# Projection stage: the first weight tiles of each projection pass are loaded earlier, with the raw weight buffers and their load semaphores moved to an outer scope

A Trainium2 kernel in raw Bass, reviewed for correctness before it was run.

## The reference

~~~python
import jax
import jax.numpy as jnp
from jax import lax
import numpy as np
D_MODEL = 1024
BATCH = 1
SEQ = 2048
DEPTH = 1
DEC_BATCH = 8
DEC_SEQ = 8
PAST_LEN = 2048
PAGE_SIZE = 128
HEAD_DIM = 64
A_HEADS = 6
A_WIDTH = A_HEADS * HEAD_DIM
DILATED = ((128, 1), (512, 4), (2048, 16))
MAX_WINDOW = 2048
BAND_BLOCK = 128
LRU_BLOCKS = 6
LRU_BLOCK_DIM = 64
LRU_WIDTH = LRU_BLOCKS * LRU_BLOCK_DIM
CONV_W = 4
LRU_C = 8.0
C_HEADS = 6
C_KDIM = 128
C_VDIM = 64
C_KWIDTH = C_HEADS * C_KDIM
C_VWIDTH = C_HEADS * C_VDIM
C_CHUNK = 64
MIX_WIDTH = A_WIDTH + LRU_WIDTH + C_VWIDTH
SPLIT_SIZES = (A_WIDTH, A_WIDTH, A_WIDTH, A_WIDTH, LRU_WIDTH, LRU_WIDTH, C_KWIDTH, C_KWIDTH, C_VWIDTH, C_VWIDTH)
IN_WIDTH = sum(SPLIT_SIZES)
RMS_EPS = 1e-6
kernel_name = 'hybrid_dilated_rglru_hgrn2_step'
def rmsnorm(x, g):
    xf = x.astype(jnp.float32)
    y = xf * lax.rsqrt(jnp.mean(xf * xf, axis=-1, keepdims=True) + RMS_EPS)
    return (y * g.astype(jnp.float32)).astype(x.dtype)
def split_columns(z):
    parts, start = [], 0
    for size in SPLIT_SIZES:
        parts.append(z[..., start:start + size])
        start += size
    return parts
def dilated_branch_prompt(q, k, v, window, dilation):
    b, s, h, dh = q.shape
    n_back = window // dilation
    m = s // dilation
    nb = -(-m // BAND_BLOCK)
    mp = nb * BAND_BLOCK
    def to_blocks(t):
        t = t.reshape(b, m, dilation, h, dh).transpose(0, 2, 1, 3, 4)
        t = jnp.pad(t, ((0, 0), (0, 0), (0, mp - m), (0, 0), (0, 0)))
        return t.reshape(b, dilation, nb, BAND_BLOCK, h, dh)
    def band(t):
        prev = jnp.pad(t, ((0, 0), (0, 0), (1, 0), (0, 0), (0, 0), (0, 0)))[:, :, :-1]
        return jnp.concatenate([prev, t], axis=3)
    qb = to_blocks(q)
    kband = band(to_blocks(k))
    vband = band(to_blocks(v))
    scores = jnp.einsum('brnqhd,brnkhd->brnhqk', qb, kband,
                        preferred_element_type=jnp.float32) * (dh ** -0.5)
    qi = jnp.arange(BAND_BLOCK)[:, None]
    ki = jnp.arange(2 * BAND_BLOCK)[None, :]
    dist = BAND_BLOCK + qi - ki
    blk = jnp.arange(nb)[:, None, None]
    valid = (dist >= 0) & (dist <= n_back) & ((blk > 0) | (ki >= BAND_BLOCK))
    scores = jnp.where(valid[:, None], scores, -jnp.inf)
    mx = jnp.max(scores, axis=-1, keepdims=True)
    p = jnp.exp(scores - mx)
    l = jnp.sum(p, axis=-1, keepdims=True)
    o = jnp.einsum('brnhqk,brnkhd->brnqhd', p, vband.astype(jnp.float32)) / jnp.swapaxes(l, 3, 4)
    lse = jnp.swapaxes((mx + jnp.log(l))[..., 0], 3, 4)
    def from_blocks(t):
        t = t.reshape(b, dilation, mp, *t.shape[4:])[:, :, :m]
        t = jnp.moveaxis(t, 1, 2)
        return t.reshape(b, s, *t.shape[3:])
    return from_blocks(o), from_blocks(lse)
def dilated_branch_sample(q, k_all, v_all, window, dilation, n_buf):
    t_len, dh = q.shape[1], q.shape[-1]
    n_back = window // dilation
    idx = n_buf + jnp.arange(t_len)[:, None] - dilation * jnp.arange(n_back + 1)[None, :]
    valid = idx >= 0
    idx = jnp.maximum(idx, 0)
    kg = jnp.take(k_all, idx, axis=1)
    vg = jnp.take(v_all, idx, axis=1)
    scores = jnp.einsum('bthd,btnhd->bthn', q, kg, preferred_element_type=jnp.float32) * (dh ** -0.5)
    scores = jnp.where(valid[:, None, :], scores, -jnp.inf)
    mx = jnp.max(scores, axis=-1, keepdims=True)
    p = jnp.exp(scores - mx)
    l = jnp.sum(p, axis=-1, keepdims=True)
    o = jnp.einsum('bthn,btnhd->bthd', p, vg.astype(jnp.float32)) / l
    return o, (mx + jnp.log(l))[..., 0]
def combine_by_denominator(branches):
    outs = jnp.stack([o for o, _ in branches], axis=0)
    lses = jnp.stack([l for _, l in branches], axis=0)
    wts = jax.nn.softmax(lses, axis=0)
    return jnp.sum(wts[..., None] * outs, axis=0)
def causal_conv(x_pad, conv_w, conv_b):
    s = x_pad.shape[1] - (CONV_W - 1)
    out = conv_b
    for j in range(CONV_W):
        out = out + x_pad[:, j:j + s] * conv_w[j]
    return out
def rg_lru(xc, h0, w_a, b_a, w_x, b_x, lam):
    bsz, s, _ = xc.shape
    xb = xc.reshape(bsz, s, LRU_BLOCKS, LRU_BLOCK_DIM)
    r = jax.nn.sigmoid(jnp.einsum('bshi,hij->bshj', xb, w_a).reshape(bsz, s, LRU_WIDTH).astype(jnp.float32)
                       + b_a.astype(jnp.float32))
    i = jax.nn.sigmoid(jnp.einsum('bshi,hij->bshj', xb, w_x).reshape(bsz, s, LRU_WIDTH).astype(jnp.float32)
                       + b_x.astype(jnp.float32))
    log_a = -LRU_C * r * jax.nn.softplus(-lam.astype(jnp.float32))
    a = jnp.exp(log_a)
    u = jnp.sqrt(-jnp.expm1(2.0 * log_a)) * (i * xc.astype(jnp.float32))
    def combine(e1, e2):
        a1, b1 = e1
        a2, b2 = e2
        return a1 * a2, a2 * b1 + b2
    a_cum, u_cum = lax.associative_scan(combine, (a, u), axis=1)
    h = a_cum * h0.astype(jnp.float32)[:, None] + u_cum
    return h, h[:, -1]
def hgrn2(q, k, v, logf, s0):
    bsz, s = q.shape[:2]
    L = min(C_CHUNK, s)
    nc = -(-s // L)
    pad = nc * L - s
    def chunks(t):
        t = jnp.pad(t, ((0, 0), (0, pad), (0, 0), (0, 0)))
        return t.reshape(bsz, nc, L, *t.shape[2:]).transpose(1, 0, 3, 2, 4)
    qc, kc, vc, fc = chunks(q), chunks(k), chunks(v), chunks(logf)
    causal = jnp.tril(jnp.ones((L, L), dtype=bool))
    def step(state, inp):
        qt, kt, vt, ft = inp
        bcum = jnp.cumsum(ft, axis=2)
        o_inter = jnp.einsum('bhld,bhdv->bhlv', qt * jnp.exp(bcum), state)
        diff = bcum[:, :, :, None, :] - bcum[:, :, None, :, :]
        decay = jnp.exp(jnp.where(causal[:, :, None], diff, -jnp.inf))
        attn = jnp.einsum('bhtd,bhtsd,bhsd->bhts', qt, decay, kt)
        o = o_inter + jnp.einsum('bhts,bhsv->bhtv', attn, vt)
        blast = bcum[:, :, -1:]
        new_state = (jnp.exp(blast[:, :, 0])[..., None] * state
                     + jnp.einsum('bhsd,bhsv->bhdv', kt * jnp.exp(blast - bcum), vt))
        return new_state, o
    s_fin, o = lax.scan(step, s0.astype(jnp.float32), (qc, kc, vc, fc))
    o = o.transpose(1, 0, 3, 2, 4).reshape(bsz, nc * L, C_HEADS, C_VDIM)[:, :s]
    return o, s_fin
def hybrid_layer(x, kv_buf, conv_buf, h0, s0, lb, norm_g, w_in, conv_w, conv_b,
                 w_a, b_a, w_x, b_x, lam, c_norm_g, w_out):
    bsz, s, _ = x.shape
    h = rmsnorm(x, norm_g)
    z = h @ w_in
    qa, ka, va, ga, xb, gb, qc, fc, ic, gc = split_columns(z)
    qa = qa.reshape(bsz, s, A_HEADS, HEAD_DIM)
    ka = ka.reshape(bsz, s, A_HEADS, HEAD_DIM)
    va = va.reshape(bsz, s, A_HEADS, HEAD_DIM)
    if kv_buf is None:
        branches = [dilated_branch_prompt(qa, ka, va, w, r) for (w, r) in DILATED]
        keep = min(MAX_WINDOW, s)
        k_state, v_state = ka[:, s - keep:], va[:, s - keep:]
    else:
        k_buf, v_buf = kv_buf
        n_buf = k_buf.shape[1]
        k_all = jnp.concatenate([k_buf.astype(ka.dtype), ka], axis=1)
        v_all = jnp.concatenate([v_buf.astype(va.dtype), va], axis=1)
        branches = [dilated_branch_sample(qa, k_all, v_all, w, r, n_buf) for (w, r) in DILATED]
        k_state, v_state = ka, va
    o_a = combine_by_denominator(branches).reshape(bsz, s, A_WIDTH) * jax.nn.silu(ga.astype(jnp.float32))
    x_pad = jnp.concatenate([conv_buf.astype(xb.dtype), xb], axis=1)
    xc = causal_conv(x_pad, conv_w, conv_b)
    hb, h_last = rg_lru(xc, h0, w_a, b_a, w_x, b_x, lam)
    o_b = hb * jax.nn.silu(gb.astype(jnp.float32))
    conv_state = x_pad[:, -(CONV_W - 1):]
    q = jax.nn.silu(qc.astype(jnp.float32)).reshape(bsz, s, C_HEADS, C_KDIM) * (C_KDIM ** -0.5)
    lbh = lb.reshape(C_HEADS, C_KDIM)
    g = lbh + (1.0 - lbh) * jax.nn.sigmoid(fc.astype(jnp.float32)).reshape(bsz, s, C_HEADS, C_KDIM)
    v = ic.astype(jnp.float32).reshape(bsz, s, C_HEADS, C_VDIM)
    oc, s_fin = hgrn2(q, 1.0 - g, v, jnp.log(g), s0)
    oc = oc * lax.rsqrt(jnp.mean(oc * oc, axis=-1, keepdims=True) + RMS_EPS)
    oc = (oc * c_norm_g.astype(jnp.float32).reshape(C_HEADS, C_VDIM)).reshape(bsz, s, C_VWIDTH)
    o_c = oc * jax.nn.silu(gc.astype(jnp.float32))
    mixed = jnp.concatenate([o_a, o_b, o_c], axis=-1).astype(x.dtype)
    y = x + mixed @ w_out
    return y, (k_state, v_state, conv_state, h_last, s_fin)
def setup_inputs(seed: int = 0) -> dict:
    key = jax.random.key(seed)
    ks = jax.random.split(key, 20)
    f32 = jnp.float32
    w_buf = min(MAX_WINDOW, PAST_LEN)
    nrm = lambda k, shape: jax.random.normal(k, shape, dtype=f32)
    return {
        'x_prompt': nrm(ks[0], (BATCH, SEQ, D_MODEL)),
        'x_sample': nrm(ks[1], (DEC_BATCH, DEC_SEQ, D_MODEL)),
        'cache_k_win': nrm(ks[2], (DEPTH, DEC_BATCH, w_buf, A_HEADS, HEAD_DIM)),
        'cache_v_win': nrm(ks[3], (DEPTH, DEC_BATCH, w_buf, A_HEADS, HEAD_DIM)),
        'state_conv': 0.5 * nrm(ks[4], (DEPTH, DEC_BATCH, CONV_W - 1, LRU_WIDTH)),
        'state_lru': 0.5 * nrm(ks[5], (DEPTH, DEC_BATCH, LRU_WIDTH)),
        'state_hgrn': 0.3 * nrm(ks[6], (DEPTH, DEC_BATCH, C_HEADS, C_KDIM, C_VDIM)),
        'norm_g': 1.0 + 0.02 * nrm(ks[7], (DEPTH, D_MODEL)),
        'w_in': nrm(ks[8], (DEPTH, D_MODEL, IN_WIDTH)) * D_MODEL ** -0.5,
        'conv_w': nrm(ks[9], (DEPTH, CONV_W, LRU_WIDTH)) * CONV_W ** -0.5,
        'conv_b': 0.01 * nrm(ks[10], (DEPTH, LRU_WIDTH)),
        'lru_w_a': nrm(ks[11], (DEPTH, LRU_BLOCKS, LRU_BLOCK_DIM, LRU_BLOCK_DIM)) * LRU_BLOCK_DIM ** -0.5,
        'lru_b_a': 0.01 * nrm(ks[12], (DEPTH, LRU_WIDTH)),
        'lru_w_x': nrm(ks[13], (DEPTH, LRU_BLOCKS, LRU_BLOCK_DIM, LRU_BLOCK_DIM)) * LRU_BLOCK_DIM ** -0.5,
        'lru_b_x': 0.01 * nrm(ks[14], (DEPTH, LRU_WIDTH)),
        'lru_lambda': jax.random.uniform(ks[15], (DEPTH, LRU_WIDTH), dtype=f32, minval=4.3, maxval=9.0),
        'hgrn_lb_logits': 0.1 * nrm(ks[16], (DEPTH, C_KWIDTH)),
        'hgrn_norm_g': 1.0 + 0.02 * nrm(ks[17], (DEPTH, C_VWIDTH)),
        'w_out': nrm(ks[18], (DEPTH, MIX_WIDTH, D_MODEL)) * MIX_WIDTH ** -0.5,
        'final_norm_g': 1.0 + 0.02 * nrm(ks[19], (D_MODEL,)),
    }
def reference(x_prompt, x_sample, cache_k_win, cache_v_win, state_conv, state_lru, state_hgrn,
              norm_g, w_in, conv_w, conv_b, lru_w_a, lru_b_a, lru_w_x, lru_b_x, lru_lambda,
              hgrn_lb_logits, hgrn_norm_g, w_out, final_norm_g):
    lb_w = jax.nn.softmax(hgrn_lb_logits.astype(jnp.float32), axis=0)
    lb_all = jnp.cumsum(lb_w, axis=0) - lb_w[0]
    bp = x_prompt.shape[0]
    xp, xs = x_prompt, x_sample
    sp, ss = [], []
    for l in range(DEPTH):
        lw = (norm_g[l], w_in[l], conv_w[l], conv_b[l], lru_w_a[l], lru_b_a[l], lru_w_x[l], lru_b_x[l],
              lru_lambda[l], hgrn_norm_g[l], w_out[l])
        xp, st_p = hybrid_layer(
            xp, None,
            jnp.zeros((bp, CONV_W - 1, LRU_WIDTH), dtype=xp.dtype),
            jnp.zeros((bp, LRU_WIDTH), dtype=jnp.float32),
            jnp.zeros((bp, C_HEADS, C_KDIM, C_VDIM), dtype=jnp.float32),
            lb_all[l], *lw)
        xs, st_s = hybrid_layer(
            xs, (cache_k_win[l], cache_v_win[l]), state_conv[l], state_lru[l], state_hgrn[l],
            lb_all[l], *lw)
        sp.append(st_p)
        ss.append(st_s)
    y_prompt = rmsnorm(xp, final_norm_g)
    y_sample = rmsnorm(xs, final_norm_g)
    k_win_prompt = jnp.stack([t[0] for t in sp])
    v_win_prompt = jnp.stack([t[1] for t in sp])
    k_win_sample = jnp.stack([t[0] for t in ss])
    v_win_sample = jnp.stack([t[1] for t in ss])
    conv_prompt = jnp.stack([t[2] for t in sp])
    conv_sample = jnp.stack([t[2] for t in ss])
    lru_prompt = jnp.stack([t[3] for t in sp])
    lru_sample = jnp.stack([t[3] for t in ss])
    hgrn_prompt = jnp.stack([t[4] for t in sp])
    hgrn_sample = jnp.stack([t[4] for t in ss])
    return (y_prompt, y_sample, k_win_prompt, v_win_prompt, k_win_sample, v_win_sample,
            conv_prompt, conv_sample, lru_prompt, lru_sample, hgrn_prompt, hgrn_sample)
_drawn_inputs = setup_inputs
def setup_inputs(seed=0):
    import zlib
    import numpy as np
    out = dict(_drawn_inputs(seed))
    spreads = {}
    factors = {'state_hgrn': 4.867,
     'lru_b_a': 21.791,
     'lru_b_x': 23.594,
     'hgrn_norm_g': 25.771,
     'final_norm_g': 8.0,
     'cache_k_win': 6.073,
     'cache_v_win': 4.733}
    for name, (base, spread) in spreads.items():
        noise = np.random.default_rng([zlib.crc32(name.encode()), seed]).standard_normal(out[name].shape)
        drawn = base * np.exp(spread * noise) if base else spread * noise
        out[name] = jnp.asarray(drawn.astype(out[name].dtype))
    for name, factor in factors.items():
        out[name] = (out[name] * factor).astype(out[name].dtype)
    return out
~~~

## The kernel before

This version passed the check below.

Parts that the change does not touch are left out, as marked.

~~~python
from contextlib import ExitStack, contextmanager
import numpy as np
import concourse.bass as bass
from concourse import mybir
F32 = mybir.dt.float32
F32R = mybir.dt.float32r
I32 = mybir.dt.int32
ALU = mybir.AluOpType
ACT = mybir.ActivationFunctionType
AX_X = mybir.AxisListType.X
P = 128
D = 1024
KD = D // P
SEQ = 2048
NB, NT = 8, 8
NS = NB * NT
T = SEQ + NS
NTILE = SEQ // P
EPS = 1e-6
HD = 64
NH = 6
AW = NH * HD
WIN = 2048
IN_W = 4608
GROUPS = [(g * 512, 512) for g in range(SEQ // 512)] + [(SEQ, NS)]
NF = 24
ZQ, ZK, ZXB, ZGB, ZQC, ZFC = 0, 3, 6, 9, 12, 18
TW = 192
NTG = 10
TK, TV, TGA, TIC, TGC = 0, 384, 768, 1152, 1536
TCOLS = NTG * TW
NEG = -1.0e30
BASE = 1
DILATED = ((128, 1), (512, 4), (2048, 16))
SCALE = HD ** -0.5
def mm3(nc, out, w_hi, w_lo, m_hi, m_lo, start, stop):
    nc.tensor.matmul(out, w_hi, m_hi, start=start, stop=False)
    nc.tensor.matmul(out, w_hi, m_lo, start=False, stop=False)
    return nc.tensor.matmul(out, w_lo, m_hi, start=False, stop=stop)
def hold(eng, sem):
    eng.sem_inc(sem, 1)
class Chain:
    def __init__(self, eng, sem, base=0):
        self.eng, self.sem, self.n, self.base = eng, sem, 0, base
    def mark(self, ins):
        self.n += 1
        ins.then_inc(self.sem, 1)
        return self.base + self.n
    def link(self, ins):
        self.eng.wait_ge(self.sem, BASE + self.mark(ins))
def constants(nc, sem, con):
    made = sem("c_made")
    with nc.Block() as block:
        @block.gpsimd
        def _(pool):
            nc.gpsimd.memset(con["one"][:], 1.0).then_inc(made, 1)
            nc.gpsimd.memset(con["mhalf"][:], -0.5).then_inc(made, 1)
            pool.wait_ge(made, BASE + 2)
            nc.gpsimd.affine_select(out=con["ident"][:], in_=con["one"][:], pattern=[[-1, P]], compare_op=ALU.is_equal,
                                    fill=0.0, base=0, channel_multiplier=1).then_inc(made, 1)
            pool.wait_ge(made, BASE + 3)
def norm_and_turn(nc, sem, g, io, con, ht):
    with ExitStack() as ctx:
        def sb(name, shape, dt=F32):
            return ctx.enter_context(nc.sbuf_tensor(name, shape, dt))
        xt = [sb(f"n_x{p}", [P, D]) for p in range(3)]
        xn = [sb(f"n_xn{p}", [P, D]) for p in range(2)]
        hf = [sb(f"n_hf{p}", [P, 4, P]) for p in range(2)]
        st = [sb(f"n_st{p}", [P, 4]) for p in range(2)]
        gk = sb("n_gk", [P, KD])
        gfull = sb("n_gfull", [P, KD, P])
        ps = [ctx.enter_context(nc.psum_tensor(f"n_ps{b}", [P, 4, P], F32)) for b in range(4)]
        x_in = [sem(f"n_x_in{p}") for p in range(3)]
        g_in = sem("n_g_in")
        squares = sem("n_squares")
        meansq = sem("n_meansq")
        rstd = sem("n_rstd")
        normed = sem("n_normed")
        turned = sem("n_turned")
        h_full = sem("n_h_full")
        h_hi = sem("n_h_hi")
        h_lo = sem("n_h_lo")
        own = sem("n_own")
        tiles = [(i, i % 2, i * P, P) for i in range(NTILE)] + [(NTILE, 0, SEQ, NS)]
        block = ctx.enter_context(nc.Block())
        @block.sync
        def _(sp):
            sp.dma_start(gk[:], io["norm_g"].rearrange("a (k p) -> p (a k)", p=P), allow_slow_non_contiguous=True).then_inc(g_in, 16)
            for i, p, t0, n in tiles:
                if i >= 3:
                    sp.wait_ge(normed, BASE + i - 2)
                src = io["xp"][t0:t0 + n, :] if t0 < SEQ else io["xs"]
                sp.dma_start(xt[i % 3][:n, :], src).then_inc(x_in[i % 3], 16)
        @block.gpsimd
        def _(pool):
            for i, p, t0, n in tiles:
                pool.wait_ge(meansq, BASE + i + 1)
                nc.gpsimd.tensor_tensor(st[p][:n, 2:3], st[p][:n, 1:2], con["mhalf"][:n, 0:1], ALU.pow).then_inc(rstd, 1)
        @block.scalar
        def _(act):
            def square(i, p, t0, n):
                act.wait_ge(x_in[i % 3], BASE + 16 * (i // 3 + 1))
                if i >= 2:
                    act.wait_ge(turned, BASE + 2 * (i - 1))
                nc.scalar.activation(xn[p][:n, :], xt[i % 3][:n, :], ACT.Square, accum_out=st[p][:n, 0:1]).then_inc(squares, 1)
            def high(i, p, t0, n):
                for q in range(2):
                    act.wait_ge(h_full, BASE + 2 * i + q + 1)
                    dst = ht[0][:, 4 * q:4 * q + 4, t0:t0 + n]
                    nc.scalar.activation(dst, hf[q][:, :, :n], ACT.Copy).then_inc(h_hi, 1)
            for i in range(len(tiles) + 1):
                if i < len(tiles):
# ... lines 113 to 116 left out
        def _(dve):
            own_steps = Chain(dve, own)
            dve.wait_ge(g_in, BASE + 16)
            for k in range(KD):
                own_steps.mark(nc.vector.tensor_scalar(gfull[:, k, :], con["one"][:], gk[:, k:k + 1], None, ALU.mult))
            dve.wait_ge(own, BASE + KD)
            def norm(i, p, t0, n):
                dve.wait_ge(squares, BASE + i + 1)
                nc.vector.tensor_scalar(st[p][:n, 1:2], st[p][:n, 0:1], 1.0 / D, EPS, ALU.mult, ALU.add).then_inc(meansq, 1)
                dve.wait_ge(rstd, BASE + i + 1)
                nc.vector.tensor_scalar(xn[p][:n, :], xt[i % 3][:n, :], st[p][:n, 2:3], None, ALU.mult).then_inc(normed, 1)
            def split(i, p, t0, n):
                for q in range(2):
# ... lines 130 to 136 left out
                for q in range(2):
                    j = 2 * i + q
                    dve.wait_ge(h_hi, BASE + j + 1)
                    nc.vector.tensor_tensor(ht[1][:, 4 * q:4 * q + 4, t0:t0 + n], hf[q][:, :, :n],
                                            ht[0][:, 4 * q:4 * q + 4, t0:t0 + n], ALU.subtract).then_inc(h_lo, 1)
            for i in range(len(tiles) + 1):
                if i < len(tiles):
                    norm(*tiles[i])
                if i >= 1:
                    split(*tiles[i - 1])
        @block.tensor
        def _(pe):
            for i, p, t0, n in tiles:
                pe.wait_ge(normed, BASE + i + 1)
                for q in range(2):
                    j = 2 * i + q
                    if j >= 4:
                        pe.wait_ge(h_full, BASE + j - 3)
                    for k in range(4):
                        c = (4 * q + k) * P
                        mm = nc.tensor.transpose(ps[j % 4][:, k, :n], xn[p][:n, c:c + P], con["ident"][:n, :n])
                    mm.then_inc(turned, 1)
def project(nc, sem, io, ht, zf, zt):
    w_v = io["w_in"].rearrange("(k p) c -> p k c", p=P)
    with ExitStack() as ctx:
        def sb(name, shape, dt=F32):
            return ctx.enter_context(nc.sbuf_tensor(name, shape, dt))
        w_raw = [sb(f"p_wraw{p}", [P, KD * TW]) for p in range(2)]
        w_hi = [sb(f"p_whi{p}", [P, KD * TW], F32R) for p in range(2)]
        w_lo = [sb(f"p_wlo{p}", [P, KD * TW], F32R) for p in range(2)]
        stage = [sb(f"p_stage{p}", [P, T]) for p in range(2)]
        RING = 8
        ring = [stage[r // 4][:, (r % 4) * TW:(r % 4 + 1) * TW] for r in range(RING)]
        bank = [ctx.enter_context(nc.psum_tensor(f"p_bank{b}", [P, 512], F32)) for b in range(8)]
        w_in_f = [sem(f"pf_w_in{p}") for p in range(2)]
        w_split = sem("pf_w_split")
        w_high = sem("pf_w_high")
        w_used = sem("pf_w_used")
        z_sum = sem("pf_z_sum")
        z_out = sem("pf_z_out")
        z_store = [sem(f"pf_z_store{p}") for p in range(2)]
        def views(n):
            v = lambda t: t[:, 0:KD * n].rearrange("p (k c) -> p k c", c=n)
            return [v(t) for t in w_raw], [v(t) for t in w_hi], [v(t) for t in w_lo]
        raw, hi, lo = views(P)
        SPANS = [(0, 3, 0), (3, 12, 6)]
        G = len(GROUPS)
        with nc.Block() as block:
            @block.sync
            def _(sp):
                for a, b, skip in SPANS:
                    with sp.Fori(a, b) as i:
                        for p in range(2):
                            sp.wait_ge(w_split, BASE + 2 * i + p + 1)
                            sp.dma_start(raw[p], w_v[:, :, bass.ds((2 * i + p + skip) * P, P)]).then_inc(w_in_f[p], 16)
            @block.scalar
            def _(act):
                act.sem_inc(z_out, G)
                with act.Fori(0, NF // 2) as i:
                    for p in range(2):
                        act.wait_ge(z_store[p], BASE + 16 * i)
                        for g, (t0, n) in enumerate(GROUPS):
                            act.wait_ge(z_sum, BASE + G * (2 * i + p + 1) + g + 1)
                            nc.scalar.activation(stage[p][:, t0:t0 + n], bank[g][:, :n], ACT.Copy).then_inc(z_out, 1)
                        act.wait_ge(z_out, BASE + G * (2 * i + p + 2))
                        act.dma_start(zf[bass.ds((2 * i + p) * P, P), :], stage[p][:, 0:T]).then_inc(z_store[p], 16)
                for p in range(2):
                    act.wait_ge(z_store[p], BASE + 16 * NF // 2)
            @block.vector
            def _(dve):
                dve.sem_inc(w_split, 2)
                with dve.Fori(0, NF // 2) as i:
                    for p in range(2):
                        dve.wait_ge(w_in_f[p], BASE + 16 * i + 16)
                        dve.wait_ge(z_sum, BASE + G * (2 * i + p))
                        nc.vector.tensor_copy(hi[p], raw[p]).then_inc(w_high, 1)
                        dve.wait_ge(w_high, BASE + 2 * i + p + 1)
                        nc.vector.tensor_tensor(lo[p], raw[p], hi[p], ALU.subtract).then_inc(w_split, 1)
            @block.tensor
            def _(pe):
                pe.sem_inc(z_sum, G)
                with pe.Fori(0, NF // 2) as i:
                    for p in range(2):
                        pe.wait_ge(w_split, BASE + 2 * i + p + 3)
                        for g, (t0, n) in enumerate(GROUPS):
                            pe.wait_ge(z_out, BASE + G * (2 * i + p) + g + 1)
                            for k in range(KD):
                                mm = mm3(nc, bank[g][:, :n], hi[p][:, k, :], lo[p][:, k, :],
                                         ht[0][:, k, t0:t0 + n], ht[1][:, k, t0:t0 + n], k == 0, k == KD - 1)
                            mm.then_inc(z_sum, 1)
        raw, hi, lo = views(TW)
        TILES = [(j * P, P) for j in range(NTILE)] + [(SEQ, NS)]
        N = len(TILES)
        w_in_t = [sem(f"pt_w_in{p}") for p in range(2)]
        t_high = sem("pt_w_high")
        t_split = sem("pt_w_split")
        t_sum = sem("pt_z_sum")
        t_out = sem("pt_z_out")
        t_store = [sem(f"pt_z_store{r}") for r in range(RING)]
        uses = [len(range(r, N, RING)) for r in range(RING)]
        SPANS = [(0, 3, AW), (3, 5, IN_W - 4 * TW - 6 * TW)]
        with nc.Block() as block:
            @block.sync
            def _(sp):
                for a, b, skip in SPANS:
                    with sp.Fori(a, b) as i:
                        for p in range(2):
                            sp.wait_ge(t_split, BASE + 2 * i + p + 1)
                            sp.dma_start(raw[p], w_v[:, :, bass.ds((2 * i + p) * TW + skip, TW)]).then_inc(w_in_t[p], 16)
            @block.scalar
            def _(act):
                act.sem_inc(t_out, N)
                with act.Fori(0, NTG) as i:
                    for j, (t0, n) in enumerate(TILES):
                        act.wait_ge(t_sum, BASE + N * i + N + j + 1)
                        act.wait_ge(t_store[j % RING], BASE + 16 * uses[j % RING] * i + 16 * (j // RING))
                        nc.scalar.activation(ring[j % RING][:n, :], bank[j % 8][:n, :TW], ACT.Copy).then_inc(t_out, 1)
                        act.wait_ge(t_out, BASE + N * i + N + j + 1)
                        act.dma_start(zt[t0:t0 + n, bass.ds(i * TW, TW)], ring[j % RING][:n, :]).then_inc(t_store[j % RING], 16)
                for r in range(RING):
                    act.wait_ge(t_store[r], BASE + 16 * NTG * uses[r])
            @block.vector
            def _(dve):
                dve.sem_inc(t_split, 2)
                with dve.Fori(0, NTG // 2) as i:
                    for p in range(2):
                        dve.wait_ge(w_in_t[p], BASE + 16 * i + 16)
                        dve.wait_ge(t_sum, BASE + N * (2 * i + p))
                        nc.vector.tensor_copy(hi[p], raw[p]).then_inc(t_high, 1)
# ... lines 266 to 268 left out
            def _(pe):
                pe.sem_inc(t_sum, N)
                with pe.Fori(0, NTG // 2) as i:
                    for p in range(2):
                        pe.wait_ge(t_split, BASE + 2 * i + p + 3)
                        for j, (t0, n) in enumerate(TILES):
                            last = N + j - 8 if j >= 8 else (8 * ((N - 1 - j) // 8) + j)
                            pe.wait_ge(t_out, BASE + N * (2 * i + p) + last + 1)
                            for k in range(KD):
                                mm = mm3(nc, bank[j % 8][:n, :TW], ht[0][:, k, t0:t0 + n], ht[1][:, k, t0:t0 + n],
                                         hi[p][:, k, :], lo[p][:, k, :], k == 0, k == KD - 1)
                            mm.then_inc(t_sum, 1)
def lru(nc, sem, io, con, zf, mb):
    NC3 = AW // P
    XPAD = 3 + SEQ
    with ExitStack() as ctx:
        def sb(name, shape, dt=F32):
            return ctx.enter_context(nc.sbuf_tensor("l_" + name, shape, dt))
# ... lines 287 to 297 left out
        ps = [ctx.enter_context(nc.psum_tensor(f"l_ps{b}", [P, 512], F32)) for b in range(8)]
# ... lines 299 to 314 left out
        smp = [xpad[p][:, XPAD:].rearrange("p (b j) -> p b j", j=11) for p in range(2)]
        per_b = lambda t, o=0: t[:, SEQ:T].rearrange("p (b t) -> p b t", t=NT)
        block = ctx.enter_context(nc.Block())
        @block.sync
        def _(sp):
# ... lines 320 to 331 left out
            def load(c):
                p = c % 2
                rows = zf[(ZXB + c) * P:(ZXB + c + 1) * P, :]
                sp.dma_start(xpad[p][:, 3:XPAD], rows[:, 0:SEQ]).then_inc(x_in[c], 16)
                sp.dma_start(smp[p][:, :, 3:11], rows[:, SEQ:T].rearrange("p (b t) -> p b t", t=NT)).then_inc(x_in[c], 16)
                sp.dma_start(gb[p][:, :], zf[(ZGB + c) * P:(ZGB + c + 1) * P, :]).then_inc(x_in[c], 16)
            def save(c):
                p = c % 2
# ... lines 340 to 389 left out
        def _(dve):
            own = Chain(dve, dve_own)
            V = nc.vector
            dve.wait_ge(par_in, BASE + 16 * (4 + 3 * NC3 + 4))
            lam = vec[:, 3, :]
            own.link(V.tensor_scalar(par[:, 2, :], lam, -1.0, None, ALU.mult))
            V.tensor_tensor(par[:, 0, :], par[:, 2, :], lam, ALU.min).then_inc(par_act, 1)
            dve.wait_ge(par_act, BASE + 2)
            own.link(V.tensor_scalar(par[:, 3, :], par[:, 1, :], 2.0, None, ALU.add))
            own.link(V.reciprocal(par[:, 3, :], par[:, 3, :]))
            own.link(V.tensor_tensor(par[:, 3, :], par[:, 3, :], par[:, 1, :], ALU.mult))
            own.link(V.tensor_tensor(par[:, 4, :], par[:, 3, :], par[:, 3, :], ALU.mult))
            own.link(V.tensor_scalar(par[:, 5, :], par[:, 4, :], 1.0 / 17, None, ALU.mult))
            for odd in range(15, 2, -2):
                own.link(V.scalar_tensor_tensor(out=par[:, 5, :], in0=par[:, 5, :], scalar=1.0 / odd, in1=par[:, 4, :],
                                                op0=ALU.add, op1=ALU.mult))
            own.link(V.scalar_tensor_tensor(out=par[:, 5, :], in0=par[:, 5, :], scalar=1.0, in1=par[:, 3, :],
                                            op0=ALU.add, op1=ALU.mult))
            own.link(V.tensor_scalar(par[:, 2, :], par[:, 2, :], 0.0, None, ALU.max))
            own.link(V.scalar_tensor_tensor(out=par[:, 2, :], in0=par[:, 5, :], scalar=2.0, in1=par[:, 2, :],
                                            op0=ALU.mult, op1=ALU.add))
            own.link(V.tensor_scalar(par[:, 6, :], par[:, 2, :], -8.0, None, ALU.mult))
            V.tensor_scalar(par[:, 7, :], par[:, 6, :], -0.5, None, ALU.mult).then_inc(params, 1)
            for c in range(NC3):
                p = c % 2
# ... lines 415 to 418 left out
                own.link(V.tensor_copy(smp[p][:, :, 0:3], cst[:, c, :].rearrange("p (b j) -> p b j", j=3)))
                parts = [(xc[:, 0:SEQ], lambda j: xpad[p][:, j:j + SEQ]), (per_b(xc), lambda j: smp[p][:, :, j:j + NT])]
                for j in range(4):
                    for n, (dst, src) in enumerate(parts):
# ... lines 423 to 454 left out
def hgrn(nc, sem, io, con, zf, zt, mt):
    W = NH * P
    HALVES = [64, 32, 16, 8, 4, 2, 1]
    NL = len(HALVES)
    NM = NL + 1
    with ExitStack() as ctx:
        def sb(name, shape, dt=F32):
            return ctx.enter_context(nc.sbuf_tensor("h_" + name, shape, dt))
        two = lambda name, shape: [sb(f"{name}{p}", shape) for p in range(2)]
        qc, fc, vv, gc = two("qc", [P, W]), two("fc", [P, W]), two("vv", [P, AW]), two("gc", [P, AW])
        sq, gg, kk, bb = two("sq", [P, W]), two("gg", [P, W]), two("kk", [P, W]), two("bb", [P, W])
# ... lines 466 to 482 left out
        lp = [ctx.enter_context(nc.psum_tensor(f"h_lp{b}", [P, 1024], F32)) for b in range(2)]
        tp = ctx.enter_context(nc.psum_tensor("h_tp", [P, 1024], F32))
        op = ctx.enter_context(nc.psum_tensor("h_op", [P, 512], F32))
        up = ctx.enter_context(nc.psum_tensor("h_up", [P, 512], F32))
# ... lines 487 to 493 left out
        S = {n: sem("h_" + n) for n in names}
# ... lines 495 to 497 left out
        def heads(t, n):
            return t[:, 0:NH * n].rearrange("p (h t) -> p h t", h=NH)
        def blocks(t, n, hs):
            return t[:, 0:NH * n].rearrange("p (c w) -> p c w", w=2 * hs)
        def levels(n):
            return [l for l in range(NL) if 2 * HALVES[l] <= (P if n == P else NT)]
        with nc.Block() as block:
            @block.sync
# ... lines 506 to 512 left out
            def _(pool):
                G = nc.gpsimd
# ... lines 515 to 542 left out
            def _(dve):
                V = nc.vector
# ... lines 545 to 553 left out
                for h in range(NH):
                    ch.link(V.tensor_scalar(heads(omf, P)[:, h, :], one[:, 0:P], lbl[:, 1, h:h + 1], None, ALU.mult))
        def each_step(eng, step):
            step(0, 0, 0, P, False, P)
# ... lines 558 to 562 left out
        with nc.Block() as block:
            @block.sync
            def _(sp):
                def load_fg(p, t0, n):
                    sp.dma_start(heads(fc[p], n), zf[ZFC * P:(ZFC + NH) * P, t0].rearrange("(h p) t -> p h t", p=P)).then_inc(ld_fg[p], 16)
                    sp.dma_start(gc[p][:n, :], zt[t0, TGC:TGC + AW]).then_inc(ld_fg[p], 16)
                def load_q(p, t0, n):
                    sp.dma_start(heads(qr[p], n), zf[ZQC * P:(ZQC + NH) * P, t0].rearrange("(h p) t -> p h t", p=P)).then_inc(ld_q[p], 16)
                def load_v(p, t0, n):
                    sp.dma_start(vv[p][:n, :], zt[t0, TIC:TIC + AW]).then_inc(ld_v[p], 16)
                def turnover(it, p, n, n2):
                    if n2:
# ... lines 575 to 600 left out
            def _(pool):
                G = nc.gpsimd
# ... lines 603 to 640 left out
            def _(act):
                A = nc.scalar.activation
# ... lines 643 to 679 left out
            def _(dve):
                V = nc.vector
                dve.sem_inc(S["out"], 2)
                v3 = lambda t: t.rearrange("p (h v) -> p h v", v=HD)
                def query_key(it, p, n):
                    w = NH * n
# ... lines 686 to 694 left out
                def decayed_query(it, p, n):
# ... lines 696 to 702 left out
                    else:
# ... lines 704 to 707 left out
                        for b in range(NB):
                            cols = slice(b * NT, (b + 1) * NT)
                            V.tensor_tensor(qdb[:, b, :].rearrange("p (h t) -> p h t", h=NH)[:, :, cols],
                                            heads(qd[p], n)[:, :, cols], heads(qc[p], n)[:, :, cols], ALU.mult).then_inc(S["qdb_r"], 1)
                            V.tensor_scalar(vb[:, b, :], vv[p][:n, :], rowm[:, b:b + 1], None, ALU.mult).then_inc(S["vb_r"], 1)
                def new_state(it, p):
                    dve.wait_ge(S["o_sum"], BASE + it + 1)
# ... lines 715 to 732 left out
                def step(it, i, p, n, prev, nxt):
# ... lines 734 to 745 left out
                    L = len(levels(n))
# ... lines 747 to 856 left out
def attend_prompt(nc, sem, io, con, zf, zt, mt):
    with ExitStack() as ctx:
        def sb(name, shape, dt=F32):
            return ctx.enter_context(nc.sbuf_tensor("a_" + name, shape, dt))
# ... lines 861 to 871 left out
        sp_ = ctx.enter_context(nc.psum_tensor("a_s", [P, SEQ], F32))
        tp = [ctx.enter_context(nc.psum_tensor(f"a_t{b}", [P, 512], F32)) for b in range(2)]
        op = [ctx.enter_context(nc.psum_tensor(f"a_o{b}", [P, 512], F32)) for b in range(2)]
# ... lines 875 to 877 left out
        S = {n: sem("a_" + n) for n in ("iota", "mask", "hi", "split", "sig", "silu", "scores", "shifted", "exped",
# ... lines 879 to 881 left out
        NG = first[-1]
# ... lines 883 to 895 left out
        with nc.Block() as block:
# ... lines 897 to 907 left out
            def _(sp):
                def load(it, p):
                    for d in range(2):
                        rows = slice(d * HD, (d + 1) * HD)
                        sp.dma_start(q2[p][rows, :], zf[bass.ds(it * HD + ZQ * P, HD), 0:SEQ]).then_inc(ld[p], 16)
                        sp.dma_start(k2[p][rows, :], zf[bass.ds(it * HD + ZK * P, HD), 0:SEQ]).then_inc(ld[p], 16)
                    for t, c in ((vv, TV), (ga, TGA)):
                        sp.dma_start(t[p][:], zt[0:SEQ, bass.ds(it * HD + c, HD)].rearrange("(n p) d -> p n d", p=P)).then_inc(ld[p], 16)
                def save(it, p):
                    sp.wait_ge(S["final"], BASE + NTILE * it + 2 * NTILE)
# ... lines 918 to 920 left out
                for name, rows, col in (("k_win_prompt", slice(0, SEQ), TK), ("v_win_prompt", slice(0, SEQ), TV),
                                        ("k_win_sample", slice(SEQ, T), TK), ("v_win_sample", slice(SEQ, T), TV)):
                    if name in io:
                        sp.dma_start(io[name], zt[rows, col:col + AW]).then_inc(windows, 16)
                with sp.Fori(0, NH // 2 - 1) as i:
                    for p in range(2):
# ... lines 927 to 953 left out
            def _(act):
                A = nc.scalar.activation
# ... lines 956 to 973 left out
            def _(dve):
                V = nc.vector
# ... lines 976 to 1052 left out
def attend_sample(nc, sem, io, con, zf, zt, mt):
    NEAR = 512
    FAR = WIN - NEAR
    (_, _), (_, _), (w3, r3) = DILATED
    NFAR = FAR // r3 * NT
    KT = (NFAR + NEAR) // P
    NK = NFAR + NEAR + NT
    R = NH * NT
    width = [P] * KT + [NT]
    with ExitStack() as ctx:
        def sb(name, shape, dt=F32):
            return ctx.enter_context(nc.sbuf_tensor("s_" + name, shape, dt))
        two = lambda name, shape, dt=F32: [sb(f"{name}{p}", shape, dt) for p in range(2)]
        kk, vv = two("k", [P, KT + 1, AW]), two("v", [P, KT + 1, AW])
        kt = sb("kt", [P, 3, NK])
# ... lines 1068 to 1078 left out
        sp_ = ctx.enter_context(nc.psum_tensor("s_s", [P, 1536], F32))
        tp = [ctx.enter_context(nc.psum_tensor(f"s_t{b}", [P, 512], F32)) for b in range(2)]
        pp = ctx.enter_context(nc.psum_tensor("s_p", [P, 1024], F32))
        op = ctx.enter_context(nc.psum_tensor("s_o", [P, 512], F32))
        ld = [sem(f"s_ld{p}") for p in range(2)]
        S = {n: sem("s_" + n) for n in ("par_in", "made", "mask", "qbd", "q_cur", "k_turned", "copied_a", "copied_v", "scores",
# ... lines 1085 to 1087 left out
        NG = len(groups)
        ODD, EVEN = NG // 2, (NG + 1) // 2
        at = lambda n: sum(width[:n])
        PB = 8
        with nc.Block() as block:
            def load(sp, it, p):
                for t, cache, c in ((kk, io["ck"], TK), (vv, io["cv"], TV)):
# ... lines 1095 to 1099 left out
                    sp.dma_start(t[p][:, NFAR // P:KT, :], src).then_inc(ld[p], 16)
                    sp.dma_start(t[p][:NT, KT, :], zt[bass.ds(it * NT + SEQ, NT), c:c + AW]).then_inc(ld[p], 16)
            @block.sync
            def _(sp):
                sp.dma_start(qs[:], zf[ZQ * P:(ZQ + 3) * P, SEQ:T].rearrange("(c p) t -> p c t", p=P)).then_inc(S["par_in"], 16)
                sp.dma_start(ga[:], zt[SEQ:T, TGA:TGA + AW]).then_inc(S["par_in"], 16)
                for p in range(2):
                    load(sp, p, p)
            @block.gpsimd
            def _(pool):
                G = nc.gpsimd
# ... lines 1111 to 1116 left out
            def _(dve):
                V = nc.vector
                ch = Chain(dve, S["mask"])
                dve.wait_ge(S["made"], BASE + 4)
                dve.wait_ge(S["par_in"], BASE + 32)
                ch.link(V.tensor_scalar(tcol[:, 1:2], tcol[:, 0:1], NT - 1, None, ALU.bitwise_and))
                ch.link(V.tensor_copy(tf[:], tcol[:, 1:2]))
                ch.link(V.tensor_scalar(dist[:, 1, :], dist[:, 0, :], tf[:, 0:1], None, ALU.add))
                multiplicity_mask(V, ch.link, dist[:, 1, :], dist[:, 0, :], cnt[:], mask[:])
                for hp in range(2):
# ... lines 1127 to 1131 left out
        with nc.Block() as block:
# ... lines 1133 to 1145 left out
            LOADS = 16 * 2 * (NFAR // P + 2)
# ... lines 1147 to 1159 left out
            def _(act):
                A = nc.scalar.activation
# ... lines 1162 to 1173 left out
            def _(dve):
                V = nc.vector
# ... lines 1176 to 1178 left out
                def body(it, i, p):
# ... lines 1180 to 1187 left out
                    dve.wait_ge(S["recip"], BASE + it + 1)
                    V.tensor_scalar(prob[p][:, :], prob[p][:, :], stat[p][:, 2:3], None, ALU.mult).then_inc(S["normed"], 1)
                    dve.wait_ge(S["o_rows"], BASE + it + 1)
                    V.tensor_copy(orow[:], op[:2 * NT, 0:AW]).then_inc(S["rows_out"], 1)
# ... lines 1192 to 1257 left out
def project_out(nc, sem, io, con, mt, mb):
    KM = 3 * AW // P
    with ExitStack() as ctx:
        def sb(name, shape, dt=F32):
            return ctx.enter_context(nc.sbuf_tensor("o_" + name, shape, dt))
        two = lambda name, shape, dt=F32: [sb(f"{name}{p}", shape, dt) for p in range(2)]
        whi, wlo = sb("whi", [P, KM, D], F32R), sb("wlo", [P, KM, D], F32R)
        wraw = two("wraw", [P, D])
# ... lines 1266 to 1270 left out
        tp = [ctx.enter_context(nc.psum_tensor(f"o_t{b}", [P, 1024], F32)) for b in range(2)]
        yp = [ctx.enter_context(nc.psum_tensor(f"o_yp{b}", [P, 1024], F32)) for b in range(2)]
# ... lines 1273 to 1276 left out
        S = {n: sem("o_" + n) for n in ("g_in", "w_hi", "w_lo", "turned", "copied", "hi", "lo", "y_sum", "resid", "square",
# ... lines 1278 to 1291 left out
        with nc.Block() as block:
            @block.sync
            def _(sp):
# ... lines 1295 to 1298 left out
                for k in range(KM):
                    if k >= 2:
                        sp.wait_ge(S["w_lo"], BASE + k - 1)
                    sp.dma_start(wraw[k % 2][:], io["w_out"][k * P:(k + 1) * P, :]).then_inc(w_ld[k % 2], 16)
                def more(it, p, n):
                    sp.wait_ge(S["lo"], BASE + it + 1)
                    load_mixed(sp, p, bass.ds((it + 2) * P, n), n)
                def done(it, p, n, x):
                    sp.wait_ge(S["out"], BASE + it + 3)
                    y = io["y_prompt"][bass.ds(it * P, P), :] if n == P else io["y_sample"]
                    sp.dma_start(y, yy[p][:n, :]).then_inc(st_[p], 16)
                    if x is not None:
                        sp.dma_start(xx[p][:x.shape[0], :], x).then_inc(x_ld[p], 16)
                more(0, 0, P)
# ... lines 1313 to 1320 left out
                done(NTILE - 2, 0, P, io["xs"])
                done(NTILE - 1, 1, P, None)
                done(NTILE, 0, NS, None)
                sp.wait_ge(st_[0], BASE + 16 * (NTILE // 2 + 1))
                sp.wait_ge(st_[1], BASE + 16 * (NTILE // 2))
# ... lines 1326 to 1335 left out
            def _(act):
                A = nc.scalar.activation
                def copy(it, i, p, n):
# ... lines 1339 to 1341 left out
                    for a, b, c in ((0, 3, 0), (6, 7, 3), (7, 9, 4)):
                        k3 = lambda t, a, b: t[:, a * P:b * P].rearrange("p (k t) -> p k t", t=P)[:, :, :n]
                        A(k3(mf[p], a, b), k3(tp[p], c, c + b - a), ACT.Copy).then_inc(S["copied"], 1)
                def square(it, i, p, n):
# ... lines 1346 to 1349 left out
            def _(dve):
                V = nc.vector
                dve.sem_inc(S["out"], 2)
                for k in range(KM):
                    dve.wait_ge(w_ld[k % 2], BASE + 16 * (k // 2 + 1))
                    V.tensor_copy(whi[:, k, :], wraw[k % 2][:]).then_inc(S["w_hi"], 1)
                    dve.wait_ge(S["w_hi"], BASE + k + 1)
                    V.tensor_tensor(wlo[:, k, :], wraw[k % 2][:], whi[:, k, :], ALU.subtract).then_inc(S["w_lo"], 1)
                dve.wait_ge(S["g_in"], BASE + 16)
                def split(it, i, p, n):
                    k3 = lambda t, a, b: t[:, a * P:b * P].rearrange("p (k t) -> p k t", t=P)[:, :, :n]
                    dve.wait_ge(ld[p], BASE + 32 * i + 32)
                    dve.wait_ge(S["copied"], BASE + 3 * it + 3)
# ... lines 1363 to 1385 left out
            def _(pe):
# ... lines 1387 to 1393 left out
                def product(it, i, p, n):
# ... lines 1395 to 1401 left out
                    y.then_inc(S["y_sum"], 1)
                pe.wait_ge(S["w_lo"], BASE + KM)
                staggered(pe, turn, product)
@contextmanager
def semaphores(nc):
    before = nc.snapshot_sems()
    def sem(name):
        made = nc.alloc_semaphore(name=name)
        nc.sync.sem_inc(made, BASE)
        return made
    yield sem
    nc.clear_and_free_semaphores(nc.allocated_since(before))
    nc.all_engine_barrier()
def build(nc, io, upto=99):
    with ExitStack() as ctx:
        scratch = lambda n, sh: io[n] if n in io else nc.dram_tensor(n, sh, F32, kind=io.get("scratch", "Internal")).ap()
        zf = scratch("zf", (NF * P, T))
        zt = scratch("zt", (T, TCOLS))
        mb = scratch("mb", (AW, T))
        mt = scratch("mt", (T, 2 * AW))
        con = {
            "ident": ctx.enter_context(nc.sbuf_tensor("c_ident", [P, P], F32)),
            "one": ctx.enter_context(nc.sbuf_tensor("c_one", [P, P], F32)),
            "mhalf": ctx.enter_context(nc.sbuf_tensor("c_mhalf", [P, 1], F32)),
        }
        with semaphores(nc) as sem:
            constants(nc, sem, con)
        if upto in (1, 99):
            with ExitStack() as stage, semaphores(nc) as sem:
                ht = [stage.enter_context(nc.sbuf_tensor(f"ht{p}", [P, KD, T], F32R)) for p in range(2)]
                norm_and_turn(nc, sem, None, io, con, ht)
                project(nc, sem, io, ht, zf, zt)
        if upto in (2, 99):
            with semaphores(nc) as sem:
                lru(nc, sem, io, con, zf, mb)
        if upto in (3, 99):
            with semaphores(nc) as sem:
                hgrn(nc, sem, io, con, zf, zt, mt)
        if upto in (4, 99):
            with semaphores(nc) as sem:
                attend_prompt(nc, sem, io, con, zf, zt, mt)
        if upto in (5, 99):
            with semaphores(nc) as sem:
                attend_sample(nc, sem, io, con, zf, zt, mt)
        if upto in (6, 99):
            with semaphores(nc) as sem:
                project_out(nc, sem, io, con, mt, mb)
_INS = {
    "x_prompt": ("xp", (SEQ, D)), "x_sample": ("xs", (NS, D)),
    "cache_k_win": ("ck", (NB, WIN, AW)), "cache_v_win": ("cv", (NB, WIN, AW)),
    "state_conv": ("state_conv", None), "state_lru": ("state_lru", None), "state_hgrn": ("state_hgrn", (NB, NH, P, HD)),
    "norm_g": ("norm_g", None), "w_in": ("w_in", (D, IN_W)), "conv_w": ("conv_w", None), "conv_b": ("conv_b", None),
    "lru_w_a": ("lru_w_a", None), "lru_b_a": ("lru_b_a", None), "lru_w_x": ("lru_w_x", None), "lru_b_x": ("lru_b_x", None),
    "lru_lambda": ("lru_lambda", None), "hgrn_lb_logits": ("hgrn_lb_logits", None), "hgrn_norm_g": ("hgrn_norm_g", None),
    "w_out": ("w_out", (3 * AW, D)), "final_norm_g": ("final_norm_g", None),
}
_OUTS = [
# ... lines 1459 to 1465 left out
def kernel(**inputs):
# ... lines 1467 to 1472 left out
    for name, (own, shape) in _INS.items():
        a = _np.ascontiguousarray(inputs[name])
        if shape is not None:
            a = a.reshape(shape)
        arrays[f"in_{own}"] = a
        io[own] = nc.dram_tensor(f"in_{own}", a.shape, _mybir.dt.from_np(a.dtype), kind="ExternalInput").ap()
    for own, shape, _ in _OUTS:
        io[own] = nc.dram_tensor(f"out_{own}", shape, _mybir.dt.float32, kind="ExternalOutput").ap()
    build(nc, io)
    r = _run(nc, [arrays], core_ids=[0])
    return tuple(r.results[0][f"out_{own}"].reshape(shape) for own, _, shape in _OUTS)
~~~

## The change

The projection stalled at the start of each of its two passes while the first pair of raw weight tiles came in from DRAM. The raw weight buffers now belong to the whole stage, so the norm-and-transpose phase loads the first two 128-column tiles behind its first three x tiles. In the same way, the tail of the feature-major pass loads the first two 192-column tiles of the token-major pass once the raw buffers are free. The sync loops of both passes then start at trip 1, and the consumers' waits stay as they were.

~~~diff
--- before.py
+++ after.py
@@ -58,9 +58,12 @@
             pool.wait_ge(made, BASE + 2)
             nc.gpsimd.affine_select(out=con["ident"][:], in_=con["one"][:], pattern=[[-1, P]], compare_op=ALU.is_equal,
                                     fill=0.0, base=0, channel_multiplier=1).then_inc(made, 1)
             pool.wait_ge(made, BASE + 3)
-def norm_and_turn(nc, sem, g, io, con, ht):
+def column_tiles(t, n):
+    return t[:, 0:KD * n].rearrange("p (k c) -> p k c", c=n)
+def norm_and_turn(nc, sem, io, con, ht, w_raw, w_in_f):
+    w_v = io["w_in"].rearrange("(k p) c -> p k c", p=P)
     with ExitStack() as ctx:
         def sb(name, shape, dt=F32):
             return ctx.enter_context(nc.sbuf_tensor(name, shape, dt))
         xt = [sb(f"n_x{p}", [P, D]) for p in range(3)]
@@ -90,8 +93,11 @@
                 if i >= 3:
                     sp.wait_ge(normed, BASE + i - 2)
                 src = io["xp"][t0:t0 + n, :] if t0 < SEQ else io["xs"]
                 sp.dma_start(xt[i % 3][:n, :], src).then_inc(x_in[i % 3], 16)
+                if i == 2:
+                    for p in range(2):
+                        sp.dma_start(column_tiles(w_raw[p], P), w_v[:, :, p * P:(p + 1) * P]).then_inc(w_in_f[p], 16)
         @block.gpsimd
         def _(pool):
             for i, p, t0, n in tiles:
                 pool.wait_ge(meansq, BASE + i + 1)
@@ -155,32 +161,30 @@
                     for k in range(4):
                         c = (4 * q + k) * P
                         mm = nc.tensor.transpose(ps[j % 4][:, k, :n], xn[p][:n, c:c + P], con["ident"][:n, :n])
                     mm.then_inc(turned, 1)
-def project(nc, sem, io, ht, zf, zt):
+def project(nc, sem, io, ht, w_raw, w_in_f, zf, zt):
     w_v = io["w_in"].rearrange("(k p) c -> p k c", p=P)
     with ExitStack() as ctx:
         def sb(name, shape, dt=F32):
             return ctx.enter_context(nc.sbuf_tensor(name, shape, dt))
-        w_raw = [sb(f"p_wraw{p}", [P, KD * TW]) for p in range(2)]
         w_hi = [sb(f"p_whi{p}", [P, KD * TW], F32R) for p in range(2)]
         w_lo = [sb(f"p_wlo{p}", [P, KD * TW], F32R) for p in range(2)]
         stage = [sb(f"p_stage{p}", [P, T]) for p in range(2)]
         RING = 8
         ring = [stage[r // 4][:, (r % 4) * TW:(r % 4 + 1) * TW] for r in range(RING)]
         bank = [ctx.enter_context(nc.psum_tensor(f"p_bank{b}", [P, 512], F32)) for b in range(8)]
-        w_in_f = [sem(f"pf_w_in{p}") for p in range(2)]
+        w_in_t = [sem(f"pt_w_in{p}") for p in range(2)]
         w_split = sem("pf_w_split")
         w_high = sem("pf_w_high")
         w_used = sem("pf_w_used")
         z_sum = sem("pf_z_sum")
         z_out = sem("pf_z_out")
         z_store = [sem(f"pf_z_store{p}") for p in range(2)]
         def views(n):
-            v = lambda t: t[:, 0:KD * n].rearrange("p (k c) -> p k c", c=n)
-            return [v(t) for t in w_raw], [v(t) for t in w_hi], [v(t) for t in w_lo]
+            return tuple([column_tiles(t, n) for t in w] for w in (w_raw, w_hi, w_lo))
         raw, hi, lo = views(P)
-        SPANS = [(0, 3, 0), (3, 12, 6)]
+        SPANS = [(1, 3, 0), (3, 12, 6)]
         G = len(GROUPS)
         with nc.Block() as block:
             @block.sync
             def _(sp):
@@ -188,8 +192,11 @@
                     with sp.Fori(a, b) as i:
                         for p in range(2):
                             sp.wait_ge(w_split, BASE + 2 * i + p + 1)
                             sp.dma_start(raw[p], w_v[:, :, bass.ds((2 * i + p + skip) * P, P)]).then_inc(w_in_f[p], 16)
+                for p in range(2):
+                    sp.wait_ge(w_split, BASE + NF + p + 1)
+                    sp.dma_start(column_tiles(w_raw[p], TW), w_v[:, :, AW + p * TW:AW + (p + 1) * TW]).then_inc(w_in_t[p], 16)
             @block.scalar
             def _(act):
                 act.sem_inc(z_out, G)
                 with act.Fori(0, NF // 2) as i:
@@ -226,16 +233,15 @@
                             mm.then_inc(z_sum, 1)
         raw, hi, lo = views(TW)
         TILES = [(j * P, P) for j in range(NTILE)] + [(SEQ, NS)]
         N = len(TILES)
-        w_in_t = [sem(f"pt_w_in{p}") for p in range(2)]
         t_high = sem("pt_w_high")
         t_split = sem("pt_w_split")
         t_sum = sem("pt_z_sum")
         t_out = sem("pt_z_out")
         t_store = [sem(f"pt_z_store{r}") for r in range(RING)]
         uses = [len(range(r, N, RING)) for r in range(RING)]
-        SPANS = [(0, 3, AW), (3, 5, IN_W - 4 * TW - 6 * TW)]
+        SPANS = [(1, 3, AW), (3, 5, IN_W - 4 * TW - 6 * TW)]
         with nc.Block() as block:
             @block.sync
             def _(sp):
                 for a, b, skip in SPANS:
@@ -1428,10 +1434,12 @@
             constants(nc, sem, con)
         if upto in (1, 99):
             with ExitStack() as stage, semaphores(nc) as sem:
                 ht = [stage.enter_context(nc.sbuf_tensor(f"ht{p}", [P, KD, T], F32R)) for p in range(2)]
-                norm_and_turn(nc, sem, None, io, con, ht)
-                project(nc, sem, io, ht, zf, zt)
+                w_raw = [stage.enter_context(nc.sbuf_tensor(f"p_wraw{p}", [P, KD * TW], F32)) for p in range(2)]
+                w_in_f = [sem(f"pf_w_in{p}") for p in range(2)]
+                norm_and_turn(nc, sem, io, con, ht, w_raw, w_in_f)
+                project(nc, sem, io, ht, w_raw, w_in_f, zf, zt)
         if upto in (2, 99):
             with semaphores(nc) as sem:
                 lru(nc, sem, io, con, zf, mb)
         if upto in (3, 99):
~~~

## The check

The check is the build for the chip, then a run in the instruction-level simulator with its race detector on. The run must end, and the outputs must be finite and agree with the reference within bounds. The ways it can end:

A. it passes
B. a data race: two accesses to the same memory (SBUF, PSUM or DRAM) that nothing orders, a PSUM bank conflict among them
C. a semaphore race: a wait that different increments can meet, or an increment or clear that is not ordered with a wait and can change what the wait sees
D. deadlock or hang: instructions wait on each other for ever, whether the build finds the cycle, the simulator stops, or the run times out
E. NaN or inf turns up in an output or on the way
F. wrong values: finite, but they differ from the reference by more than the check allows
G. a read of memory that was never written or still holds another tile's data, or an access out of bounds
H. the build refuses the kernel: no space, an operand or instruction that the hardware rules do not allow, or a check of the builder such as low-precision accumulation
I. the chip stops the program with an error

## The review, before the run

**Raw buffers, first pass.** `w_raw[p]` is written by the new DMA under `if i == 2:` and read by VectorE in the projection block.
- The order is `dve.wait_ge(w_in_f[p], BASE + 16 * i + 16)`, which at i=0 needs 17: the `BASE` increment from sync plus the full 16 of the DMA.
- The DMA may still be in flight when the norm block closes. That is harmless, because the buffer and its semaphore live in `build` and outlast both functions.
- `attend_sample` already does the same: its first block issues the `ld[p]` loads, and that block's visible vector code does not wait on `ld`.

**Reuse in the first pass.** Sync now starts at i=1 with `sp.wait_ge(w_split, BASE + 2 * i + p + 1)`.
- VectorE preloads 2 and adds 1 per split, so after split m the value is BASE+m+3.
- Load m=2 waits for BASE+3, which means split 0 is done.
- Split m−2 is always finished before load m overwrites the buffer, and that split's wait on `w_in_f` consumed the earlier DMA. Each semaphore therefore has only one load in flight.

**Increment count, first pass.** Per p there is 1 prefetch, 2 loads from (1,3) and 9 from (3,12). That makes 12 loads, against 12 trips of `Fori(0, NF // 2)`.

**Prefetch for the second pass.** `sp.wait_ge(w_split, BASE + NF + p + 1)` asks for BASE+25 and BASE+26.
- Splits 22 and 23 bring the count to exactly those values, and they are the last reads of `raw[0]` and `raw[1]`. The waits are reachable and late enough.
- `tensor_copy` reads `raw` too, but VectorE waits on `w_high` before the subtract, so the copy is covered by the same increment.
- The wider 192-column view covers 1536 columns, the whole allocation. Nothing else uses columns 1024 to 1535 in the first pass.
- PE may still be reading `hi` and `lo` then, but the DMA does not touch them.

**Increment count, second pass.** `w_in_t[p]` gets 1+2+2 = 5 loads for the 5 trips of `Fori(0, NTG // 2)`. Later loads wait on `t_split` from BASE+3, which is split 0 of that pass. `w_in_t` is now allocated before the first block, so sync's base increment precedes the DMA that uses it.

**Column indices.** The old i=0 trip gave `(p)*P` and `AW + p*TW`. The new static slices `p * P` and `AW + p * TW` are the same. The second spans with their skips are unchanged.

**Space.** In the norm phase, per partition: `ht` 135168 B, norm buffers 28736 B, constants about 1 KB, and the newly resident `w_raw` 12288 B. The total is about 177 KB, under the roughly 208 KiB the Trainium skill's SBUF page leaves on trn2. Projection keeps its old total of about 190 KB. `w_raw` sits outside the norm function's allocation scope, so `w_hi`, `w_lo` and `stage` cannot land on it while the DMA is pending.

**Deadlock.** The prefetch follows the x loads of tiles 0 to 2, which need no wait, and it waits on nothing itself. Tile 3 still waits only for `normed`. The tail waits depend on VectorE and PE progress, neither of which needs the second-pass load during the first block.

**Python details.**
- The inner `for p in range(2)` shadows the tile's `p`, but the body does not use `p` afterwards.
- `views` still returns three lists, and the tail uses `column_tiles(w_raw[p], TW)` rather than the rebound `raw`.
- Names stay unique, and the stage uses the same number of semaphores.

**Clearing.** `clear_and_free_semaphores` runs after the second pass, when VectorE has waited for every load.

**Numerics.** Operands and accumulation order are unchanged.

The place that deserves the least trust is the pair of DMAs left in flight over a block boundary. The semaphore waits close it.

Chances: A 94%, B 2%, C 1%, D 1%, E 0%, F 0.5%, G 0.5%, H 1%, I 0%.
Forecast: A.

## The result

The version failed with a semaphore race.

~~~text
SemaphoreRace: DVE (I-955) waits for semaphore $120 pf_z_sum >= 1, which can be met by PE (I-977) (incremented it to 5) and also by SP (I-776) (incremented it to 6): on hardware the wait may pass after either.
~~~

## The repair

A later version passed the same check. Against the failing version:

~~~diff
--- before.py
+++ after.py
@@ -179,18 +179,19 @@
         w_used = sem("pf_w_used")
         z_sum = sem("pf_z_sum")
         z_out = sem("pf_z_out")
         z_store = [sem(f"pf_z_store{p}") for p in range(2)]
         def views(n):
             return tuple([column_tiles(t, n) for t in w] for w in (w_raw, w_hi, w_lo))
         raw, hi, lo = views(P)
         SPANS = [(1, 3, 0), (3, 12, 6)]
         G = len(GROUPS)
+        nc.all_engine_barrier()
         with nc.Block() as block:
             @block.sync
             def _(sp):
                 for a, b, skip in SPANS:
                     with sp.Fori(a, b) as i:
                         for p in range(2):
                             sp.wait_ge(w_split, BASE + 2 * i + p + 1)
                             sp.dma_start(raw[p], w_v[:, :, bass.ds((2 * i + p + skip) * P, P)]).then_inc(w_in_f[p], 16)
                 for p in range(2):
@@ -235,18 +236,19 @@
         TILES = [(j * P, P) for j in range(NTILE)] + [(SEQ, NS)]
         N = len(TILES)
         t_high = sem("pt_w_high")
         t_split = sem("pt_w_split")
         t_sum = sem("pt_z_sum")
         t_out = sem("pt_z_out")
         t_store = [sem(f"pt_z_store{r}") for r in range(RING)]
         uses = [len(range(r, N, RING)) for r in range(RING)]
         SPANS = [(1, 3, AW), (3, 5, IN_W - 4 * TW - 6 * TW)]
+        nc.all_engine_barrier()
         with nc.Block() as block:
             @block.sync
             def _(sp):
                 for a, b, skip in SPANS:
                     with sp.Fori(a, b) as i:
                         for p in range(2):
                             sp.wait_ge(t_split, BASE + 2 * i + p + 1)
                             sp.dma_start(raw[p], w_v[:, :, bass.ds((2 * i + p) * TW + skip, TW)]).then_inc(w_in_t[p], 16)
             @block.scalar
~~~

## Which parts matter

Each of these was run through the same check:

- only the part of the repair at lines 188 to 188 (from `with nc.Block() as block:`) of the failing version: failed with a semaphore race ("SemaphoreRace: DVE (I-1613) waits for semaphore $126 pt_z_sum >= 1, which can be met by PE (I-1635) (incremented it to 17) and also by SP (I-1297) (incremented it to 18): on hardware the wait may pass after either.")
- only the part of the repair at lines 244 to 244 (from `with nc.Block() as block:`) of the failing version: failed with a semaphore race, as before

## Why

**The fault.** `semaphores` gives each semaphore its base value with an instruction on the sync engine: `nc.sync.sem_inc(made, BASE)`. `project` allocates `z_sum` after the norm block and before its own block, so SP performs this increment between the two. PE opens its part of the new block with `pe.sem_inc(z_sum, G)`, where G = 5. Nothing in the code shown orders these two increments.

VectorE waits with `dve.wait_ge(z_sum, BASE + G * (2 * i + p))`. The threshold 1 in the message gives 1 + 5(2i + p) = 1, so this is i = 0, p = 0. In the recorded run PE acted first (0 to 5) and SP second (5 to 6). Either increment alone meets `>= 1`, and that is the message.

**Why the earlier version passed.** VectorE waits on `w_in_f[p]` just before it waits on `z_sum`. Before the change, SP issued that load inside the projection block. In SP's program order the load came after every base increment that `project` makes ahead of that block, the one of `z_sum` included. A landed load therefore proved that `z_sum` already held its base, so the wait was met before it began, whatever PE had done.

The change moved the first loads into the norm block. `w_in_f[0]` now reaches 1 + 16 = 17 from instructions SP issued before `z_sum` was allocated. The threshold is unchanged, but passing it no longer says anything about SP's later increments.

**The second pass.** The fault is there too. `t_sum` is allocated between the two projection blocks, and PE opens with `pe.sem_inc(t_sum, N)`, where N = 17. The first loads on `w_in_t` are now issued at the end of the previous block. The run with only the first barrier shows it: `pt_z_sum >= 1` can be met by PE (to 17) or SP (to 18).

**The repair.** It adds `nc.all_engine_barrier()` before each of the two projection blocks. SP reaches the barrier only after its base increments in program order, and no other engine enters the block before the barrier. Each first wait then starts with the base already in place.

This is a real ordering and does not merely quiet the checker. Both lines are needed. The first alone leaves the `pt_z_sum` race, and the second alone still fails with a semaphore race as before.

**What needed no repair.** The column slices, the trip ranges `(1, 3, ...)`, the buffer reuse waits on `w_split` and `t_split`, and the move of `w_raw` are all unchanged in the version that passes.

**What is not settled.**
- Only one race is reported per run. Other early waits may have been exposed. For example, VectorE's wait on `z_sum` at i = 0, p = 1 asks for 6, which PE's 5 reaches with either SP's base or PE's first matmul increment. Not run separately.
- The code of `Block` is not printed. That entering a block does not wait for SP's preceding instructions is inferred from the failure and from the repair.
- Allocating both passes' semaphores in `build`, ahead of the prefetch DMA, should restore the old order without a barrier. Not run.

## On a chip

Probably only the checker objects. Every threshold printed in `project` includes `BASE`, so a late base increment can only delay a wait, and the two reported waits guard a buffer half that no matmul of that pass has read yet. Keeping these first writes behind the previous block's reads is left to the end of that block, and the code of `Block` is not printed. This rests on the arithmetic of the code; no run on a chip is shown.

## The review in hindsight

The review checked the order of base increments for one semaphore only: "`w_in_t` is now allocated before the first block, so sync's base increment precedes the DMA that uses it." It did not ask the same of `z_sum` and `t_sum`, which SP now increments after the DMA that VectorE waits for. It counted loads and splits, but it never wrote out who increments `z_sum` or what its first wait asks for.

The precedent covered the load in flight but not the base increments: "`attend_sample` already does the same". There, the semaphores `ld` and `S` are allocated before its first block, and no allocation is visible between its two blocks. `project` allocates between blocks both times.

The closing line, "The semaphore waits close it", holds for the data in `w_raw`. It overlooks that the old wait on `w_in_f` also carried SP's program order. Three printed lines pointed to the risk: `nc.sync.sem_inc(made, BASE)`, `pe.sem_inc(z_sum, G)`, and a VectorE wait whose threshold at i = p = 0 is 1.

## What to carry to other kernels

When a load moves earlier, list what its completion wait proved besides the data: that the issuing engine had reached the load in its program, with its earlier waits and the increments that initialise other semaphores behind it. It did not prove that the engine's earlier compute instructions had finished, unless the engine had waited for or drained them. For each semaphore with two initial incrementers, check that a first wait which either can meet is ordered after one of them. If semaphores are initialised by one engine between two blocks, look for a barrier, or a wait on later work of that engine, ahead of each wait that other increments could meet without the initial one.
